# A change to a kernel

A Trainium2 kernel in raw Bass. Each change is traced through the code before it is run; then its result is given, and at the end why.

## The inputs

From the reference program:

~~~python
D_MODEL = 1024
BATCH = 1
SEQ = 512
DEPTH = 1
MLA_HEADS = 8
MLA_NOPE = 64
MLA_ROPE = 32
MLA_V = 64
MLA_QK = MLA_NOPE + MLA_ROPE
MLA_Q_RANK = 384
MLA_KV_RANK = 256
ROPE_THETA = 10000.0
NSA_HEADS = 8
NSA_KV_HEADS = 2
NSA_GROUP = NSA_HEADS // NSA_KV_HEADS
NSA_HEAD_DIM = 64
N_BRANCH = 3
CMP_BLOCK = 32
CMP_STRIDE = 16
CMP_HIDDEN = 128
SEL_BLOCK = 64
SEL_TOP_N = 16
WINDOW = 512
FORCE_SCORE = 1e4
REL_BUCKETS = 32
REL_MAX_DIST = 128
D_FF = 4 * D_MODEL
Q_BLOCK = 128
SEL_Q_BLOCK = 64
EPS = 1e-6
MLA_OUT = MLA_HEADS * MLA_V
NSA_OUT = NSA_HEADS * NSA_HEAD_DIM
MIX_WIDTH = MLA_OUT + NSA_OUT
IN_SPLIT_SIZES = (MLA_Q_RANK, MLA_KV_RANK, MLA_ROPE, NSA_HEADS * NSA_HEAD_DIM,
                  2 * N_BRANCH * NSA_KV_HEADS * NSA_HEAD_DIM, N_BRANCH * NSA_HEADS)
D_IN = sum(IN_SPLIT_SIZES)
kernel_name = "hymba_mla_nsa_hybrid_block"
_drawn_inputs = setup_inputs
def setup_inputs(seed: int = 0) -> dict:
    key = jax.random.key(seed)
    ks = jax.random.split(key, 21)
    L = DEPTH
    def nrm(k, shape, scale):
        return jax.random.normal(k, shape, jnp.float32) * scale
    def gain(k, shape):
        return 1.0 + 0.01 * jax.random.normal(k, shape, jnp.float32)
    return {
        "x": nrm(ks[0], (BATCH, SEQ, D_MODEL), 1.0),
        "ln1_g": gain(ks[1], (L, D_MODEL)),
        "w_in": nrm(ks[2], (L, D_MODEL, D_IN), D_MODEL ** -0.5),
        "mla_cq_norm_g": gain(ks[3], (L, MLA_Q_RANK)),
        "mla_ckv_norm_g": gain(ks[4], (L, MLA_KV_RANK)),
        "mla_w_uq": nrm(ks[5], (L, MLA_Q_RANK, MLA_HEADS * MLA_QK), MLA_Q_RANK ** -0.5),
        "mla_w_ukv": nrm(ks[6], (L, MLA_KV_RANK, MLA_HEADS * (MLA_NOPE + MLA_V)), MLA_KV_RANK ** -0.5),
        "mla_q_gain": gain(ks[7], (L, MLA_QK)),
        "mla_k_gain": gain(ks[8], (L, MLA_QK)),
        "nsa_q_gain": gain(ks[9], (L, NSA_HEAD_DIM)),
        "nsa_k_gain": gain(ks[10], (L, N_BRANCH, NSA_HEAD_DIM)),
        "nsa_cmp_pe": nrm(ks[11], (L, 2, CMP_BLOCK, NSA_HEAD_DIM), 0.1),
        "nsa_cmp_w1": nrm(ks[12], (L, 2, CMP_BLOCK * NSA_HEAD_DIM, CMP_HIDDEN), (CMP_BLOCK * NSA_HEAD_DIM) ** -0.5),
        "nsa_cmp_w2": nrm(ks[13], (L, 2, CMP_HIDDEN, NSA_HEAD_DIM), CMP_HIDDEN ** -0.5),
        "rel_bias": nrm(ks[14], (REL_BUCKETS, NSA_HEADS), 0.5),
        "grp_norm_mla": gain(ks[15], (L, MLA_OUT)),
        "grp_norm_nsa": gain(ks[16], (L, NSA_OUT)),
        "w_o": nrm(ks[17], (L, MIX_WIDTH, D_MODEL), MIX_WIDTH ** -0.5),
        "ln2_g": gain(ks[18], (L, D_MODEL)),
        "w_up": nrm(ks[19], (L, D_MODEL, D_FF), D_MODEL ** -0.5),
        "w_down": nrm(ks[20], (L, D_FF, D_MODEL), D_FF ** -0.5),
    }
def setup_inputs(seed=0):
    import zlib
    import numpy as np
    out = dict(_drawn_inputs(seed))
    spreads = {}
    factors = {'ln1_g': 4.749,
     'mla_cq_norm_g': 8.0,
     'mla_ckv_norm_g': 7.623,
     'mla_q_gain': 8.0,
     'mla_k_gain': 8.0,
     'nsa_q_gain': 8.0,
     'nsa_k_gain': 8.0,
     'grp_norm_mla': 8.0,
     'grp_norm_nsa': 8.0,
     'ln2_g': 7.643}
    for name, (base, spread) in spreads.items():
        noise = np.random.default_rng([zlib.crc32(name.encode()), seed]).standard_normal(out[name].shape)
        drawn = base * np.exp(spread * noise) if base else spread * noise
        out[name] = __import__('jax').numpy.asarray(drawn.astype(out[name].dtype))
    for name, factor in factors.items():
        out[name] = (out[name] * factor).astype(out[name].dtype)
    return out
~~~

## The kernel

This version passes the check below. Parts that the changes do not touch are left out, as marked.

~~~python
from contextlib import ExitStack
import concourse.bass as bass
import numpy as np
from concourse import mybir
F32 = mybir.dt.float32
F32R = mybir.dt.float32r
ALU = mybir.AluOpType
ACT = mybir.ActivationFunctionType
AX = mybir.AxisListType
P = 128
D_MODEL, SEQ, D_FF = 1024, 512, 4096
NT = SEQ // P
KD = D_MODEL // P
HEADS = 8
NOPE, ROPE, QK, VD = 64, 32, 96, 64
Q_RANK, KV_RANK = 384, 256
HD = 64
CMP_BLOCK, CMP_STRIDE, CMP_HIDDEN = 32, 16, 128
N_CMP = SEQ // CMP_STRIDE - 1
NC = 32
BUCKETS, MAX_DIST = 32, 128
EPS = 1e-6
MASKED = 1e30
LEAST = 1e29
_KV = Q_RANK + KV_RANK + ROPE + HEADS * HD
IN_BLOCKS = {
# ... lines 27 to 32 left out
BLOCK_COLS = {b: sum(n for _, n in cols) for b, cols in IN_BLOCKS.items()}
UP_HALF = D_FF // P // 2
RAW, RING = 3, 5
def weight_pieces():
    out = []
    def add(what, count, width, split=True, first=0):
        out.extend((what, i, width, split) for i in range(first, count))
# ... lines 40 to 49 left out
    for half in range(2):
# ... lines 51 to 54 left out
PIECES = weight_pieces()
PIECE_AT = {(what, i): n for n, (what, i, _, _) in enumerate(PIECES)}
SPLIT_AT = {n: m for m, n in enumerate(n for n, p in enumerate(PIECES) if p[3])}
SPLITS = list(SPLIT_AT)
NEAR = 640
FAR = SEQ + SEQ - CMP_STRIDE
FAR_LEAST = CMP_STRIDE * (NC - 1) + CMP_BLOCK - 1
VEC = NEAR + FAR
class Signal:
    def __init__(self, nc, ctx, name, known, step=1):
        self.sem = ctx.enter_context(nc.semaphore(name))
        self.name, self.known, self.step, self.count = name, known, step, 0
    def mark(self, key=0):
        self.count += self.step
        self.known[self.name, key] = self.count
        return self.sem, self.step
    def at(self, key=0):
        return self.sem, self.known.get((self.name, key), self.step)
UNITS = [("mla", t, h) for t in range(NT) for h in range(HEADS)]
N_MLA = len(UNITS)
for _b, _t in (("sel", 3), ("win", 3), ("sel", 2), ("win", 2), ("cmp", 3), ("sel", 1), ("cmp", 2), ("win", 1), ("cmp", 1),
               ("sel", 0), ("win", 0), ("cmp", 0)):
    UNITS += [(_b, _t, h) for h in range(1 if _b == "cmp" else HEADS)]
OUTS = list(dict.fromkeys(u[0:2] for u in UNITS))
QK_ROWS = [(b, t) for b in ("uq", "ukv") for t in range(NT)]
TURN_AT = {2: QK_ROWS[-2], 5: QK_ROWS[-1]}
PARTS = [o for o in OUTS if o[0] in ("win", "cmp")]
MIXES = [(0, t) for t in range(NT)] + [(1, t) for t in reversed(range(NT))]
WO_JOBS = [(g, t, c) for g, t in ((0, 0), (0, 1), (0, 2), (0, 3), (1, 3), (1, 2), (1, 1), (1, 0)) for c in range(2)]
WO_UNITS = [28, 28, 28, 28, 28, 30, 31, 31, 31, 32, 33, 34, 36, 37, 38, 41, 49, 50, 51, 52, 54, 55, 56, 57, 64, 65, 74, 75]
WO_AT = {}
for _n, _u in enumerate(WO_UNITS):
    WO_AT.setdefault(_u, []).append((*WO_JOBS[_n // 2], _n % 2))
LN2_AT = {3: (60, 66), 2: (62, None)}
WO_LAST = {0: NT - 1, 1: 0}
WO_SPLIT = {0: 2, 1: 3, 2: 5, 3: 9, 4: 9, 5: 42, 6: 44, 7: 44}
ROWS = [(b, t) for b in ("nq", "nkv", "cmp") for t in range(NT)]
def unit_of(row, piece_):
    return 2 * (4 * row + piece_) // 3
ROW_END = [unit_of(r, 3) for r in range(len(ROWS))]
PAIR_KEYS = {ROW_END[8 + t] + 1: t for t in range(NT)}
PAIR_QUERIES = {25: 3, N_MLA + 12: 2, N_MLA + 23: 1, N_MLA + 41: 0}
DENSE = [("cq", t) for t in range(NT)] + [("ckv", t) for t in range(NT)]
DENSE += [("uq", t, c) for t in range(NT) for c in range(2)]
DENSE += [("ukv", t, c) for t in range(NT) for c in range(2)]
DENSE += [("nq", t) for t in range(NT)] + [("nkv", t) for t in range(NT)] + [("cmp", t) for t in range(NT)]
DENSE += [("wo", *job) for job in WO_JOBS]
for _h in range(2):
    DENSE += [("up", _h, f) for f in range(UP_HALF)]
    DENSE += [("down", _h, c, i) for c in range(2) for i in range(UP_HALF // 2)]
def last_user(piece):
    what, i, _, _ = PIECES[piece]
    if what in ("uq", "ukv"):
        return (what, NT - 1, 1)
    if what == "wo":
        return ("wo", i // 4, WO_LAST[i // 4], i // 2 % 2)
    if what[0] == "up":
        return (*what, i)
    if what[0] == "down":
        return (*what, i)
    return (what, NT - 1)
SPLIT_AFTER, SPLIT_AT_UNIT = {}, {}
_early = (("cq", NT - 1), ("ckv", NT - 1), ("uq", NT - 1, 1), ("ukv", NT - 1, 1))
for _m, _n in enumerate(SPLITS[RING:]):
    _g = last_user(SPLITS[_m])
    _what = PIECES[_n][0]
    if _what == "wo":
        SPLIT_AT_UNIT.setdefault(N_MLA + WO_SPLIT[PIECES[_n][1]], []).append(_n)
    elif _g == ("wo", 0, NT - 1, 1):
        SPLIT_AT_UNIT.setdefault(N_MLA + 58, []).append(_n)
# ... lines 125 to 130 left out
def out_of(n):
    return OUTS.index(UNITS[n][0:2])
CONST_AT, _at = {}, 0
for _name, _n in (("ident", P), ("mask", SEQ), ("rope", NT * 64), ("g_q", QK), ("g_k", QK), ("g_nq", HD), ("g_nk", 3 * HD),
                  ("pe", 2 * CMP_BLOCK // 2), ("w2", 2 * HD), ("rel", HEADS)):
    if _name == "rel":
        CONST_LOADED = _at
    CONST_AT[_name] = (_at, _n)
    _at += _n
CONST_COLS = _at
def build(nc, a, out, known):
    with ExitStack() as ctx:
        base = (nc.sbuf_base + 63) // 64 * 64
        top = [base]
        def place(name, cols, dt=F32, at=None, parts=P):
            off = top[0] if at is None else at
            if at is None:
                top[0] += cols * 4
            assert off + cols * 4 <= nc.sbuf_usable_end, (name, off)
            return nc.alloc_sbuf_tensor_at(name, [parts, cols], dt, offset=off)[:, :]
        def psum(name):
            return ctx.enter_context(nc.psum_tensor(name, [P, 512], F32))[:, :]
        def signal(name, step=1):
            return Signal(nc, ctx, name, known, step)
# ... lines 155 to 158 left out
        act_hi = place("act_hi", KD * SEQ, F32R).rearrange("p (k s) -> p k s", k=KD)
        act_lo = place("act_lo", KD * SEQ, F32R).rearrange("p (k s) -> p k s", k=KD)
# ... lines 161 to 218 left out
        gain_ln2 = place("gain_ln2", D_MODEL, at=r_nk)
# ... lines 220 to 228 left out
        def const(name, parts=P):
            at, n = CONST_AT[name]
            return consts[0:parts, at:at + n]
# ... lines 232 to 234 left out
        def stat(n):
            stat_at[0] += n
            assert stat_at[0] <= 384
            return stats[:, stat_at[0] - n:stat_at[0]]
# ... lines 239 to 247 left out
        D, T, S, O = banks[0:2], banks[2:4], banks[4:6], banks[6:8]
        TD = T + D
# ... lines 250 to 264 left out
        summed, scaled, turn_lo = signal("summed"), signal("scaled"), signal("turn_lo")
# ... lines 266 to 271 left out
        vec_dram = nc.dram_tensor("bias_by_distance", [HEADS, VEC], F32, kind="Internal").ap()
        def bank_of(kind, key):
            return known.get(("bank", kind, key), 0)
        def raw_free(n):
            what, i, _, split = PIECES[n]
            if split:
                return lo_done.at(n)
            return turned.at(("hid", i // 2)) if i % 2 else taps_used.at(n)
        def used_by(n):
            what, i, _, _ = PIECES[n]
            last = {"uq": Q_RANK // P, "ukv": KV_RANK // P, "wo": 2}.get(what, 4)
            if what[0] == "up":
                return dense_done.at((*what, i))
            if what[0] == "down":
                return mixed.at((*what, NT - 1)) if i == UP_HALF // 2 - 1 else piece_used.at(n)
            if i % last < last - 1:
                return piece_used.at(n)
            return dense_done.at(last_user(n))
        def up_bank(half, f):
            return ((S + O) if half == 0 else (D + T))[f % 4]
        def down_banks(half, c):
            return (D + T) if (half + c) % 2 == 0 else (S + O)
        def backwards(tiles):
            return tiles[:, :, ::-1]
# ... lines 296 to 298 left out
            def load_x(t):
                sp.dma_start(x[:, t, :], a["x"][t * P:(t + 1) * P, :]).then_inc(*x_in[t].mark())
# ... lines 301 to 315 left out
        def _(pool):
# ... lines 317 to 320 left out
            pool.dma_start(onehot, a["onehot"]).then_inc(*onehot_in.mark("table"))
            def rsqrt(key, out_, in_, width, after=None):
                pool.tensor_scalar(in_, in_, 1.0 / width, EPS, ALU.mult, ALU.add).then_inc(*pool_step.mark(("ms", key)))
                pool.wait_ge(*pool_step.at(("ms", key)))
                n = in_.shape[1]
                pool.tensor_tensor(out_, in_, half_neg[0:in_.shape[0], 0:n], ALU.pow).then_inc(*rsqrt_done.mark(key))
# ... lines 327 to 350 left out
            def head_rsqrt(name, t):
                b = t % 2
                ss, rs = ss_row[:, 8 * b:8 * b + 8], rs_row[:, 8 * b:8 * b + 8]
                pool.wait_ge(*summed.at((name, t)))
                if name == "ukv":
                    pool.tensor_scalar(ss, ss, ss_kr[:, t:t + 1], 1.0, ALU.add, ALU.mult).then_inc(*pool_step.mark(("kr", t)))
                    pool.wait_ge(*pool_step.at(("kr", t)))
                rsqrt((name, t), rs, ss, QK)
# ... lines 359 to 380 left out
            pool.wait_ge(*dense_done.at(("ukv", NT - 1, 1)))
            pool.dma_start(bias, bass.AP(vec_dram.tensor, 0, [[1, P], [VEC, HEADS], [1, SEQ]])).then_inc(*bias_in.mark())
            for b in ("nq", "nkv"):
                for t in range(NT):
# ... lines 385 to 408 left out
            def sum_branches(kind, t):
                if kind == "cmp":
                    pool.wait_ge(*o_summed.at(("win", t)))
                pool.wait_ge(*dve_step.at(("o", kind, t)))
                pool.tensor_tensor(o_nsa[:, t % 2, :], o_nsa[:, t % 2, :], raw_row[:, PARTS.index((kind, t)) % 2, :], ALU.add).then_inc(*o_summed.mark((kind, t)))
            pool.wait_ge(*pair_lo.at(("k", NT - 1)))
            pool.dma_start(gain_ln2, a["gain_ln2"]).then_inc(*gain2_in.mark())
            pool.wait_ge(*gaing_in.at())
            for t in range(NT):
# ... lines 418 to 427 left out
            def ln2_rsqrt(t):
                pool.wait_ge(*squares.at(("ln2", t)))
                rsqrt(("ln2", t), rs_ln[:, t:t + 1], ss_ln[:, t:t + 1], D_MODEL)
            mix_row_of(1, 1)
# ... lines 432 to 437 left out
        def _(act):
            act.dma_start(gain_ln1, a["gain_ln1"]).then_inc(*gain1_in.mark())
            act.dma_start(ident, a["consts"][:, 0:P]).then_inc(*ident_in.mark())
            def split_hi(n):
                m, width = SPLIT_AT[n], PIECES[n][2]
                act.wait_ge(*raw_in[n % RAW].at(n))
                if m >= RING:
                    act.wait_ge(*used_by(SPLITS[m - RING]))
                act.activation(w_hi[:, m % RING, 0:width], raw[:, n % RAW, 0:width], ACT.Copy).then_inc(*hi_done.mark(n))
            def after(group):
                for n in SPLIT_AFTER.get(group, ()):
                    split_hi(n)
            def to_hi(key, dst, cols, width):
                act.wait_ge(*turned.at(key))
                src = TD[bank_of("T", key)][:, 0:cols * width].rearrange("p (k s) -> p k s", k=cols)
                if key[0] == "mix":
                    src = backwards(src)
                act.activation(dst, src, ACT.Copy).then_inc(*turn_hi.mark(key))
            def ln1_square(t):
                act.wait_ge(*x_in[t].at())
                if t:
                    act.wait_ge(*squares.at(("ln1", t - 1)))
                act.activation(ln_sq, x[:, t, :], ACT.Square, accum_out=ss_ln[:, t:t + 1]).then_inc(*squares.mark(("ln1", t)))
            def ln1_his(t):
                for half in range(2):
                    to_hi(("ln1", t, half), act_hi[:, 4 * half:4 * half + 4, t * P:(t + 1) * P], 4, P)
# ... lines 464 to 498 left out
            def turned_out(name, t, half):
                key = (name, t, half)
                act.wait_ge(*turned.at(key))
                src = TD[bank_of("T", key)][0:QK, :].rearrange("p (h s) -> p h s", h=4)
                if name == "uq":
                    src = backwards(src)
                dst = m_q[0:QK, t, 4 * half:4 * half + 4, :] if name == "uq" else m_k[0:QK, 4 * half:4 * half + 4, t * P:(t + 1) * P]
                act.activation(dst, src, ACT.Copy).then_inc(*copied.mark(("turned", key)))
# ... lines 507 to 533 left out
            def exp_unit(n):
                kind, t, h = UNITS[n]
                nk = 2 * P if kind == "cmp" else (t + 1) * P
                act.wait_ge(*lows.at(n))
                if n >= 2:
                    act.wait_ge(*turned.at(("p", n - 2)))
                if kind == "cmp":
                    act.activation(p_buf[:, n % 2, 0:nk], s_buf[:, n % 2, 0:nk], ACT.Exp, scale=-1.0).then_inc(*probs.mark(n))
                else:
                    m, d = (h + 8 * out_of(n)) % 16, h + 8 * (out_of(n) % 4)
                    act.activation(p_buf[:, n % 2, 0:nk], s_buf[:, n % 2, 0:nk], ACT.Exp, scale=-1.0,
                                   bias=neg_max[:, m:m + 1], accum_out=den[:, d:d + 1]).then_inc(*probs.mark(n))
            def pt_out(n):
                kind, t, h = UNITS[n]
                nk = 2 * P if kind == "cmp" else (t + 1) * P
                act.wait_ge(*turned.at(("p", n)))
                if n >= 2:
                    act.wait_ge(*mixed.at(n - 2))
                act.activation(pt_buf[:, n % 2, 0:nk], TD[bank_of("T", ("p", n))][:, 0:nk], ACT.Copy).then_inc(*act_pt.mark(n))
            def row_in(key):
# ... lines 554 to 571 left out
                else:
# ... lines 573 to 576 left out
                    act.activation(two_b(raw_row[:, j, :]), src[:, :, 0, :], ACT.Copy).then_inc(*copied.mark(key))
            def unit_step(n, last):
                if n - 3 >= 0 and (n - 3) % 2 == 0:
                    pt_out(n - 3)
                if n - 1 >= 0 and n - 1 < last:
                    exp_unit(n - 1)
            def pair_his(n):
# ... lines 584 to 592 left out
                if n in PAIR_QUERIES:
                    t = PAIR_QUERIES[n]
                    dst = q_pairs[t % 2]
                    if n >= N_MLA:
                        act.wait_ge(*(mixed.at(N_MLA - 1) if t == 2 else scores.at(UNITS.index(("win", t + 2, HEADS - 1)))))
                    act.wait_ge(*dve_step.at(("turned", ("nq", t))))
                    act.activation(dst[0:64, 0:4, :], n_q[0:64, :, t * P:(t + 1) * P], ACT.Copy)
# ... lines 600 to 613 left out
            def top_taps(t):
                act.wait_ge(*turned.at(("taps", t)))
                bank = TD[bank_of("T", ("taps", t))][:, 0:2 * P].rearrange("p (j s) -> p j s", j=2)
                for i in range(2):
                    act.activation(tap_planes[0:HD, 2 * i:2 * i + 2, t * P:(t + 1) * P], bank[HD * i:HD * i + HD, :, :],
                                   ACT.Copy).then_inc(*copied.mark(("taps", t, i)))
            def mix_square(g, t):
                src = o_mla[:, t, :] if g == 0 else o_nsa[:, t % 2, :]
                i = MIXES.index((g, t))
                if i:
                    act.wait_ge(*squares.at(("mix", *MIXES[i - 1])))
                act.activation(square, src, ACT.Square, accum_out=ss_mix[:, g * NT + t:g * NT + t + 1]).then_inc(*squares.mark(("mix", g, t)))
# ... lines 626 to 630 left out
                if n == N_MLA:
                    row_in(ROWS[-1])
                    pair_his(n)
            def ln_square(t):
                act.wait_ge(*x2_done.at((1, t, 1)))
                if t < NT - 1:
                    act.wait_ge(*squares.at(("ln2", t + 1)))
                act.activation(ln2_sq, x[:, t, :], ACT.Square, accum_out=ss_ln[:, t:t + 1]).then_inc(*squares.mark(("ln2", t)))
            def ln_his(t):
                for half in range(2):
                    to_hi(("ln2", t, half), act_hi[:, 4 * half:4 * half + 4, t * P:(t + 1) * P], 4, P)
            last = len(UNITS)
            for n in range(N_MLA, last + 3):
                if n - 3 >= N_MLA and (n - 3) % 2 == 0:
                    pt_out(n - 3)
                if n - 1 >= N_MLA and n - 1 < last:
                    exp_unit(n - 1)
                u = n - N_MLA
                if u:
                    pair_his(n)
                if u in (1, 3, 5, 7):
                    top_taps(u // 2)
                if u in (6, 8, 10, 12):
                    act.wait_ge(*o_used.at(("mla", u // 2 - 3)))
                    mix_square(0, u // 2 - 3)
                if u in (15, 19):
                    kv = (u - 15) // 4
                    act.wait_ge(*dve_step.at(("z", kv)))
                    act.activation(z_buf[:, 1, kv, :], z_buf[:, 0, kv, :], ACT.Exp, scale=-1.0).then_inc(*exp_small.mark(kv))
                if u in (20, 22, 24, 26):
                    t = u // 2 - 10
                    to_hi(("mix", 0, t), act_hi[:, 0:4, t * P:(t + 1) * P], 4, P)
                done = n - 5
                if done >= N_MLA and (done < last) and UNITS[done][0] == "cmp" and UNITS[done][1] > 0:
                    t = UNITS[done][1]
                    act.wait_ge(*o_summed.at(("cmp", t)))
                    mix_square(1, t)
                done = n - 10
                if done >= N_MLA and UNITS[done][0] == "cmp":
                    t = UNITS[done][1]
                    to_hi(("mix", 1, t), act_hi[:, 4:8, t * P:(t + 1) * P], 4, P)
                for m in SPLIT_AT_UNIT.get(n, ()):
                    split_hi(m)
                for t in (3, 2):
                    if u == LN2_AT[t][0]:
                        ln_square(t)
            ln_his(3)
            act.wait_ge(*o_used.at(("cmp", 0)))
            mix_square(1, 0)
            ln_square(1)
            to_hi(("mix", 1, 0), act_hi[:, 4:8, 0:P], 4, P)
            ln_his(2)
            ln_square(0)
            ln_his(1)
            after(("wo", 1, 0, 0))
            ln_his(0)
            after(("wo", 1, 0, 1))
            for half in range(2):
                for f in range(UP_HALF):
                    key = ("up", half, f)
                    act.wait_ge(*dense_done.at(key))
                    if f >= 2 or half:
                        act.wait_ge(*sq_done.at((half, f - 2) if f >= 2 else (0, UP_HALF - 2 + f)))
                    act.activation(relu_b[:, f % 2, :], up_bank(half, f), ACT.Relu).then_inc(*relu_done.mark((half, f)))
                    after(key)
                    act.wait_ge(*sq_done.at((half, f)))
# ... lines 697 to 701 left out
        def _(dve):
            def split_lo(n):
                m, width = SPLIT_AT[n], PIECES[n][2]
                dve.wait_ge(*hi_done.at(n))
                dve.tensor_tensor(w_lo[:, m % RING, 0:width], raw[:, n % RAW, 0:width],
                                  w_hi[:, m % RING, 0:width].bitcast(F32), ALU.subtract).then_inc(*lo_done.mark(n))
            def after(group):
                for n in SPLIT_AFTER.get(group, ()):
                    split_lo(n)
            def to_lo(key, dst, hi, cols):
                dve.wait_ge(*turn_hi.at(key))
                src = TD[bank_of("T", key)][:, 0:cols * P].rearrange("p (k s) -> p k s", k=cols)
                if key[0] == "mix":
                    src = backwards(src)
                dve.tensor_tensor(dst, src, hi.bitcast(F32), ALU.subtract).then_inc(*turn_lo.mark(key))
            def ln_rows(t, name, gain):
                dve.wait_ge(*rsqrt_done.at((name, t)))
                rows_ = ln_row if name == "ln1" else ln2_row
                before = t - 2 if name == "ln1" else t + 2
                if before in range(NT):
                    dve.wait_ge(*turned.at((name, before, 1)))
                dve.scalar_tensor_tensor(rows_[:, t % 2, :], x[:, t, :], rs_ln[:, t:t + 1], gain, ALU.mult, ALU.mult).then_inc(*scaled.mark((name, t)))
            def ln_lows(t, name):
                for half in range(2):
                    to_lo((name, t, half), act_lo[:, 4 * half:4 * half + 4, t * P:(t + 1) * P],
                          act_hi[:, 4 * half:4 * half + 4, t * P:(t + 1) * P], 4)
# ... lines 728 to 744 left out
                dve.tensor_copy(bias_vec[:, lo:hi], TD[bank_of("T", ("vec", j))][0:8, 0:hi - lo]).then_inc(*dve_step.mark(f"vec{j}"))
            def latent_row(name, t):
                lo, hi, c = (0, Q_RANK, t) if name == "cq" else (Q_RANK, Q_RANK + KV_RANK, NT + t)
                dve.wait_ge(*rsqrt_done.at((name, t)))
                dve.wait_ge(*copied.at((name, t)))
                dve.scalar_tensor_tensor(c_row[:, t, lo:hi], c_row[:, t, lo:hi], rs_c[:, c:c + 1], gain_c[:, lo:hi],
                                         ALU.mult, ALU.mult).then_inc(*scaled.mark((name, t)))
# ... lines 752 to 763 left out
            def head_sums(name, t):
                n = QK if name == "uq" else NOPE
                if name == "uq":
                    to_lo(("ckv", t), c_lo[:, 3:5, t * P:(t + 1) * P], c_hi[:, 3:5, t * P:(t + 1) * P], 2)
                after((name, t, 0))
                dve.wait_ge(*squares.at((name, t, 1)))
                dve.tensor_reduce(ss_row[:, 8 * (t % 2):8 * (t % 2) + 8], qk_sq[:, 0:HEADS * n].rearrange("p (h n) -> p h n", h=HEADS),
                                  AX.X, ALU.add).then_inc(*summed.mark((name, t)))
                after((name, t, 1))
# ... lines 773 to 799 left out
            def low_unit(n):
# ... lines 801 to 806 left out
                if kind == "cmp":
# ... lines 808 to 814 left out
                    dve.wait_ge(*dve_step.at(("c1", t)))
                    dve.tensor_scalar(nm, nm, LEAST, None, ALU.min).then_inc(*dve_step.mark(("c2", t)))
                    dve.wait_ge(*dve_step.at(("c2", t)))
                    dve.tensor_tensor(s3, s3, nm.unsqueeze(2).to_broadcast([P, HEADS, NC]), ALU.subtract).then_inc(*lows.mark(n))
# ... lines 819 to 823 left out
            def pt_out(n):
                kind, t, h = UNITS[n]
                nk = 2 * P if kind == "cmp" else (t + 1) * P
                dve.wait_ge(*turned.at(("p", n)))
                if n >= 2:
                    dve.wait_ge(*mixed.at(n - 2))
                dve.tensor_copy(pt_buf[:, n % 2, 0:nk], TD[bank_of("T", ("p", n))][:, 0:nk]).then_inc(*dve_pt.mark(n))
            def out_row(kind, t):
                m = OUTS.index((kind, t))
                bank = O[m % 2].rearrange("p (h n) -> p h n", h=HEADS)
                d, r = den[:, 8 * (m % 4):8 * (m % 4) + 8], rden[:, 8 * (m % 4):8 * (m % 4) + 8]
                n = max(i for i, u in enumerate(UNITS) if u[0] == kind and u[1] == t)
                dve.wait_ge(*probs.at(n))
                if kind == "cmp":
                    dve.wait_ge(*dve_step.at(("den", t)))
                dve.tensor_scalar(d, d, 1e-30, None, ALU.max).then_inc(*dve_step.mark(("d1", kind, t)))
                dve.wait_ge(*dve_step.at(("d1", kind, t)))
                dve.reciprocal(r, d).then_inc(*dve_step.mark(("d2", kind, t)))
                dve.wait_ge(*dve_step.at(("d2", kind, t)))
                if kind != "mla":
                    j = ("cmp", "sel", "win").index(kind)
                    dve.tensor_tensor(r, r, gates[:, t, 8 * j:8 * j + 8], ALU.mult).then_inc(*dve_step.mark(("d3", kind, t)))
                    dve.wait_ge(*dve_step.at(("d3", kind, t)))
                rb = r.unsqueeze(2).to_broadcast([P, HEADS, HD])
                dve.wait_ge(*mixed.at(n))
                if kind == "mla":
                    dve.tensor_tensor(o_mla[:, t, :].rearrange("p (h n) -> p h n", h=HEADS), bank, rb, ALU.mult).then_inc(*o_used.mark((kind, t)))
                elif kind == "sel":
                    if t < 2:
                        dve.wait_ge(*mix_done.at((1, t + 2)))
                    dve.tensor_tensor(o_nsa[:, t % 2, :].rearrange("p (h n) -> p h n", h=HEADS), bank, rb, ALU.mult).then_inc(*o_used.mark((kind, t)))
                else:
                    i = PARTS.index((kind, t))
                    tmp = raw_row[:, i % 2, :]
                    if i >= 2 and PARTS[i - 2][1]:
                        dve.wait_ge(*o_summed.at(PARTS[i - 2]))
                    elif i >= 2:
                        dve.wait_ge(*o_used.at(PARTS[i - 2]))
                    dve.tensor_tensor(tmp.rearrange("p (h n) -> p h n", h=HEADS), bank, rb, ALU.mult).then_inc(*dve_step.mark(("o", kind, t)))
                    if t == 0:
                        dve.wait_ge(*dve_step.at(("o", kind, t)))
                        dve.wait_ge(*o_used.at(("sel" if kind == "win" else "win", t)))
                        dve.tensor_tensor(o_nsa[:, t % 2, :], o_nsa[:, t % 2, :], tmp, ALU.add).then_inc(*o_used.mark((kind, t)))
            def nsa_sum(key):
                b, t = key
                n = 8 if b == "nq" else 4
                dve.wait_ge(*squares.at(key))
                dve.tensor_reduce(ss_row[:, 8 * (t % 2):8 * (t % 2) + n], square[:, 0:n * HD].rearrange("p (h n) -> p h n", h=n),
                                  AX.X, ALU.add).then_inc(*summed.mark(key))
# ... lines 873 to 894 left out
            def nsa_turned(key):
                b, t = key
                k = 4 if b == "nq" else 2
                dve.wait_ge(*turned.at(key))
                dst = (n_q if b == "nq" else n_k)[:, :, t * P:(t + 1) * P]
                src = TD[bank_of("T", key)][:, 0:k * P].rearrange("p (k s) -> p k s", k=k)
                dve.tensor_copy(dst, backwards(src) if b == "nq" else src).then_inc(*dve_step.mark(("turned", key)))
            def gate_row(t):
                dve.wait_ge(*copied.at(("cmp", t)))
                g = gates[:, t, :]
                dve.tensor_scalar(g, g, 1.0, None, ALU.add).then_inc(*dve_step.mark(("g0", t)))
                dve.wait_ge(*dve_step.at(("g0", t)))
                dve.reciprocal(g, g).then_inc(*dve_step.mark(("g1", t)))
# ... lines 908 to 955 left out
            def low_taps(t):
                bank = TD[bank_of("T", ("taps", t))][:, 0:2 * P].rearrange("p (j s) -> p j s", j=2)
                lo = int(t == 0)
                for i in range(2):
                    dve.wait_ge(*copied.at(("taps", t, i)))
                    dve.tensor_copy(tap_planes[HD:P, 2 * i:2 * i + 2, t * P - 1 + lo:(t + 1) * P - 1],
                                    bank[HD * i:HD * i + HD, :, lo:]).then_inc(*dve_step.mark(("taps", t, i)))
            def mix_lows(g, t):
                at = (slice(None), slice(4 * g, 4 * g + 4), slice(t * P, (t + 1) * P))
                to_lo(("mix", g, t), act_lo[at], act_hi[at], 4)
            def compress(u):
# ... lines 967 to 974 left out
                    dve.tensor_copy(gates, TD[bank_of("T", "gates")][:, 0:NT * 24].rearrange("p (t n) -> p t n", t=NT)).then_inc(*dve_step.mark("gates"))
# ... lines 976 to 981 left out
                    dve.tensor_copy(bias_c[:, :, g, :], TD[bank_of("T", ("bc", g))].rearrange("p (t n) -> p t n", t=NT)).then_inc(*dve_step.mark(("bc", g)))
# ... lines 983 to 985 left out
                if u in (14, 18):
# ... lines 987 to 990 left out
                    dve.wait_ge(*dve_step.at(("pe", kv)))
                    dve.tensor_scalar(z_buf[:, 0, kv, :], bank[:, 0:2 * N_CMP], pe_col[:, kv:kv + 1], None, ALU.add).then_inc(*dve_step.mark(("z", kv)))
                if u in (16, 21):
                    kv = (u - 16) // 5
                    dve.wait_ge(*exp_small.at(kv))
                    e = z_buf[:, 1, kv, :]
                    dve.tensor_scalar(e, e, 1.0, None, ALU.add).then_inc(*dve_step.mark(("e1", kv)))
                    dve.wait_ge(*dve_step.at(("e1", kv)))
                    dve.reciprocal(z_buf[:, 2, kv, :], e).then_inc(*dve_step.mark(("e2", kv)))
# ... lines 1000 to 1032 left out
            def residual(g, t, c):
                dve.wait_ge(*dense_done.at(("wo", g, t, c)))
                if g:
                    dve.wait_ge(*x2_done.at((0, t, c)))
                xs = x[:, t, 512 * c:512 * c + 512]
                dve.tensor_tensor(xs, D[bank_of("D", ("wo", g, t, c))], xs, ALU.add).then_inc(*x2_done.mark((g, t, c)))
            last = len(UNITS)
            dve.wait_ge(*bias_in.at())
            for n in range(N_MLA, last + 9):
                if n - 3 >= N_MLA and n - 3 < last and (n - 3) % 2 == 1:
                    pt_out(n - 3)
                if n < last:
                    low_unit(n)
                compress(n - N_MLA)
                if n > N_MLA + 1:
                    pair_los(n)
                if n - 1 >= N_MLA and n - 1 < last and UNITS[n - 1][0] == "cmp":
                    t, m = UNITS[n - 1][1], out_of(n - 1)
                    dve.wait_ge(*probs.at(n - 1))
                    dve.tensor_reduce(den[:, 8 * (m % 4):8 * (m % 4) + 8], p_buf[:, (n - 1) % 2, 0:256].rearrange("p (h c) -> p h c", h=HEADS),
                                      AX.X, ALU.add).then_inc(*dve_step.mark(("den", t)))
                done = n - 5
                if done >= N_MLA and done < last:
                    kind, t, h = UNITS[done]
                    if kind == "cmp" or h == HEADS - 1:
                        out_row(kind, t)
                for m in SPLIT_AT_UNIT.get(n, ()):
                    split_lo(m)
                if n == last + 4:
                    ln_lows(3, "ln2")
                for g, t, c, j in WO_AT.get(n - N_MLA, ()):
                    if j:
                        residual(g, t, c)
                done = n - 11
                if done >= N_MLA and done < last and UNITS[done][0] == "cmp":
                    mix_lows(1, UNITS[done][1])
                for t in (3, 2):
                    if n - N_MLA == LN2_AT[t][1]:
                        dve.wait_ge(*gain2_in.at())
                        ln_rows(t, "ln2", gain_ln2)
            dve.wait_ge(*rsqrt_done.at(("mix", 1, 0)))
            dve.wait_ge(*turned.at(("mix", 1, 2)))
            dve.scalar_tensor_tensor(mix_row[:, 1, :], o_nsa[:, 0, :], rs_mix[:, NT:NT + 1], gain_grp[:, 512:1024],
                                     ALU.mult, ALU.mult).then_inc(*mixed_last.mark())
            ln_rows(2, "ln2", gain_ln2)
            mix_lows(1, 0)
            ln_rows(1, "ln2", gain_ln2)
            residual(1, 0, 0)
            residual(1, 0, 1)
            ln_lows(2, "ln2")
            ln_lows(1, "ln2")
            ln_rows(0, "ln2", gain_ln2)
            after(("wo", 1, 0, 0))
            ln_lows(0, "ln2")
            after(("wo", 1, 0, 1))
            for half in range(2):
                for f in range(UP_HALF):
                    dve.wait_ge(*relu_done.at((half, f)))
                    if f >= 2 or half:
                        dve.wait_ge(*a_lo_done.at((half, f - 2) if f >= 2 else (0, UP_HALF - 2 + f)))
                    dve.tensor_tensor(sq_b[:, f % 2, :], relu_b[:, f % 2, :], relu_b[:, f % 2, :], ALU.mult).then_inc(*sq_done.mark((half, f)))
                    after(("up", half, f))
                    dve.wait_ge(*a_hi_done.at((half, f)))
                    dve.tensor_tensor(a_lo[:, f, :], sq_b[:, f % 2, :], a_hi[:, f, :].bitcast(F32), ALU.subtract).then_inc(*a_lo_done.mark((half, f)))
                for c in range(2):
                    for i in range(UP_HALF // 2):
                        after(("down", half, c, i))
                    for t in range(NT):
                        dve.wait_ge(*mixed.at(("down", half, c, t)))
                        xs = x[:, t, 512 * c:512 * c + 512]
                        if half:
                            dve.wait_ge(*x2_done.at(("part", c, t)))
                        done = y_done.mark((t, c)) if half else x2_done.mark(("part", c, t))
                        dve.tensor_tensor(xs, down_banks(half, c)[t], xs, ALU.add).then_inc(*done)
        @block.tensor
        def _(pe):
            bank_users = {"D": [], "T": []}
            def take(kind, key, freed_by):
                users = bank_users[kind]
                if len(users) >= 2:
                    sig, k = users[-2]
                    pe.wait_ge(*sig.at(k))
                known["bank", kind, key] = len(users) % 2
                users.append((sig_key := freed_by))
                return (D if kind == "D" else T)[(len(users) - 1) % 2]
            def three(dst, act_cols, n, w_cols, start, stop):
                a_h, a_l = act_cols
                w_h, w_l = w_cols
                pe.matmul(dst, a_h, w_h, start=start, stop=False)
                pe.matmul(dst, a_h, w_l, start=False, stop=False)
                return pe.matmul(dst, a_l, w_h, start=False, stop=stop)
            def piece(what, i):
                n = PIECE_AT[what, i]
                pe.wait_ge(*lo_done.at(n))
                m = SPLIT_AT[n] % RING
                return w_hi[:, m, :], w_lo[:, m, :]
            def used(ins, what, i):
                ins.then_inc(*piece_used.mark(PIECE_AT[what, i]))
            def turn(key, tiles, freed_by, kind="T", step=P):
                bank = take(kind, key, freed_by)
                if kind == "D":
                    known["bank", "T", key] = 2 + known["bank", "D", key]
                for i, tile in enumerate(tiles):
                    k, m = tile.shape
                    ins = pe.transpose(bank[0:m, i * step:i * step + k], tile, ident[0:k, 0:k])
                ins.then_inc(*turned.mark(key))
            def turn_ln(name, t):
                pe.wait_ge(*scaled.at((name, t)))
                rows_ = ln_row if name == "ln1" else ln2_row
                for half in range(2):
                    turn((name, t, half), [rows_[:, t % 2, (4 * half + k) * P:(4 * half + k + 1) * P] for k in range(4)],
                         (turn_lo, (name, t, half)))
            def project(block_, t, pieces=range(4)):
                n = BLOCK_COLS[block_]
                key = (block_, t)
                if pieces[0] == 0:
                    take("D", key, (copied, key))
                dst = D[known["bank", "D", key]][:, 0:n]
                if block_ == "cq":
                    pe.wait_ge(*turn_lo.at(("ln1", t, 1)))
                for i in pieces:
                    h, l = piece(block_, i)
                    for j in range(2):
                        k = 2 * i + j
                        ins = three(dst, (act_hi[:, k, t * P:(t + 1) * P], act_lo[:, k, t * P:(t + 1) * P]), n,
                                    (h[:, j * n:(j + 1) * n], l[:, j * n:(j + 1) * n]), k == 0, k == KD - 1)
                    if i < 3 and t == NT - 1:
                        used(ins, block_, i)
                if pieces[-1] == 3:
                    ins.then_inc(*dense_done.mark(key))
            def expand(name, t, c):
                k0, kn, w = (0, 3, 4 * QK) if name == "uq" else (3, 2, 4 * (NOPE + VD))
                key = (name, t, c)
                dst = take("D", key, (copied, key))[:, 0:w]
                pe.wait_ge(*turn_lo.at(("cq" if name == "uq" else "ckv", t)))
                for k in range(kn):
                    h, l = piece(name, k)
                    ins = three(dst, (c_hi[:, k0 + k, t * P:(t + 1) * P], c_lo[:, k0 + k, t * P:(t + 1) * P]), w,
                                (h[:, c * w:(c + 1) * w], l[:, c * w:(c + 1) * w]), k == 0, k == kn - 1)
                    if t == NT - 1 and c == 1 and k < kn - 1:
                        used(ins, name, k)
                ins.then_inc(*dense_done.mark(key))
            def turn_heads(name, t):
                pe.wait_ge(*roped.at((name, t)))
                for half in range(2):
                    turn((name, t, half), [qk_out[:, (4 * half + h) * QK:(4 * half + h + 1) * QK] for h in range(4)],
                         (copied, ("turned", (name, t, half))))
# ... lines 1180 to 1193 left out
            def turn_latent(name, t):
                lo, n = (0, 3) if name == "cq" else (Q_RANK, 2)
                pe.wait_ge(*scaled.at((name, t)))
                turn((name, t), [c_row[:, t, lo + k * P:lo + (k + 1) * P] for k in range(n)], (turn_lo, (name, t)))
# ... lines 1198 to 1207 left out
            def score_unit(n):
# ... lines 1209 to 1211 left out
                if n >= 2:
                    pe.wait_ge(*(dve_step.at(("c0", UNITS[n - 2][1])) if UNITS[n - 2][0] == "cmp" else lows.at(n - 2)))
                if kind == "mla":
                    if h % 4 == 0:
# ... lines 1216 to 1232 left out
            def turn_unit(n):
                kind, t, h = UNITS[n]
                pe.wait_ge(*probs.at(n))
                count = 2 if kind == "cmp" else t + 1
                turn(("p", n), [p_buf[:, n % 2, j * P:(j + 1) * P] for j in range(count)], (act_pt if n % 2 == 0 else dve_pt, n))
# ... lines 1238 to 1254 left out
            def turn_nsa(key):
                b, t = key
                pe.wait_ge(*scaled.at(key))
                turn(key, [o_nsa[:, t % 2, k * P:(k + 1) * P] for k in range(4 if b == "nq" else 2)], (dve_step, ("turned", key)))
# ... lines 1259 to 1273 left out
            def turn_taps(t):
                turn(("taps", t), [raw_cmp[:, t, j * P:(j + 1) * P] for j in range(2)], (dve_step, ("taps", t, 1)), kind="D")
# ... lines 1276 to 1291 left out
            def turn_mix(g, t):
                pe.wait_ge(*(mixed_last.at() if (g, t) == (1, 0) else mix_done.at((g, t))))
                turn(("mix", g, t), [mix_row[:, MIXES.index((g, t)) % 2, k * P:(k + 1) * P] for k in range(4)],
                     (turn_lo, ("mix", g, t)), kind="D")
# ... lines 1296 to 1329 left out
            def project_out(g, t, c, j):
                key = ("wo", g, t, c)
                if j == 0:
                    take("D", key, (x2_done, (g, t, c)))
                    pe.wait_ge(*turn_lo.at(("mix", g, t)))
                dst = D[known["bank", "D", key]]
                i = 4 * g + 2 * c + j
                h, l = piece("wo", i)
                for k in range(2):
                    chunk = 4 * g + 2 * j + k
                    ins = three(dst, (act_hi[:, chunk, t * P:(t + 1) * P], act_lo[:, chunk, t * P:(t + 1) * P]), 512,
                                (h[:, k * 512:(k + 1) * 512], l[:, k * 512:(k + 1) * 512]), j == 0 and k == 0, j == 1 and k == 1)
                if j:
                    ins.then_inc(*dense_done.mark(key))
                elif t == WO_LAST[g]:
                    used(ins, "wo", i)
            last = len(UNITS)
            pe.wait_ge(*dve_step.at(("turned", ROWS[7])))
            for n in range(N_MLA, last + 10):
                if n < last:
                    if UNITS[n] == ("cmp", NT - 1, 0):
                        pe.wait_ge(*dve_step.at("k_cmp"))
                    score_unit(n)
                compress(n - N_MLA)
                if n - 2 >= N_MLA and n - 2 < last:
                    turn_unit(n - 2)
                if n - 4 >= N_MLA and n - 4 < last:
                    mix_unit(n - 4)
                if n - 9 >= N_MLA and n - 9 < last and UNITS[n - 9][0] == "cmp":
                    turn_mix(1, UNITS[n - 9][1])
                for job in WO_AT.get(n - N_MLA, ()):
                    project_out(*job)
                if n == last + 3:
                    turn_ln("ln2", 3)
            def up(half, f, cols):
                dst = up_bank(half, f)[:, cols]
                h, l = piece(("up", half), f)
                for k in range(KD):
                    ws = slice(k * P, (k + 1) * P)
                    pe.matmul(dst, h[:, ws], act_hi[:, k, cols], start=k == 0, stop=False)
                    pe.matmul(dst, h[:, ws], act_lo[:, k, cols], start=False, stop=False)
                    ins = pe.matmul(dst, l[:, ws], act_hi[:, k, cols], start=False, stop=k == KD - 1)
                return ins
            for c in range(2):
                for j in range(2):
                    project_out(1, 0, c, j)
            for t in (2, 1):
                turn_ln("ln2", t)
            pe.wait_ge(*turn_lo.at(("ln2", 1, 1)))
            up(0, 0, slice(P, SEQ))
            up(0, 1, slice(P, SEQ))
            turn_ln("ln2", 0)
            pe.wait_ge(*turn_lo.at(("ln2", 0, 1)))
            for f in range(2):
                up(0, f, slice(0, P)).then_inc(*dense_done.mark(("up", 0, f)))
            for half in range(2):
                for f in range(2 * (1 - half), UP_HALF):
                    if f >= 4:
                        pe.wait_ge(*relu_done.at((half, f - 4)))
                    elif half:
                        pe.wait_ge(*x2_done.at(("part", 0, f)))
                    up(half, f, slice(0, SEQ)).then_inc(*dense_done.mark(("up", half, f)))
                for c in range(2):
                    for i in range(UP_HALF // 2):
                        h, l = piece(("down", half, c), i)
                        for t in range(NT):
                            dst = down_banks(half, c)[t]
                            if i == 0 and (half or c):
                                if c == 1:
                                    pe.wait_ge(*relu_done.at((half, UP_HALF - 4 + t)))
# ... lines 1400 to 1411 left out
def t5_bucket(dist):
    n = np.maximum(dist, 0)
    exact = BUCKETS // 2
    large = np.log(np.maximum(n, 1).astype(np.float32) / np.float32(exact)) / np.float32(np.log(MAX_DIST / exact))
    large = np.minimum(exact + (large * np.float32(BUCKETS - exact)).astype(np.int32), BUCKETS - 1)
    return np.where(n < exact, n, large)
# ... lines 1418 to 1420 left out
    half = ROPE // 2
# ... lines 1422 to 1430 left out
    return np.eye(P, dtype=np.float32), mask, rope.reshape(P, -1), onehot
def kernel(**inputs):
# ... lines 1433 to 1470 left out
    for _ in range(2):
        nc = bacc.Bacc("TRN2", target_bir_lowering=False, num_devices=1)
        ins = {k: nc.dram_tensor(k, x.shape, mybir.dt.from_np(x.dtype), kind="ExternalInput").ap() for k, x in arrays.items()}
        out = nc.dram_tensor("y", (SEQ, D_MODEL), F32, kind="ExternalOutput").ap()
# ... lines 1475 to 1478 left out
~~~

## The check

Each version is built for the chip and then run in the instruction-level simulator with its race detector on. The run must end, and the outputs must be finite and agree with the reference within bounds. A version can fail by a data race, a semaphore race, a deadlock, NaN or inf, wrong values, a read of memory that it has not written, or a refusal by the build. The simulator fills memory that was never written with NaN and refuses most reads of bytes that still belong to an earlier tile.

## Change 1, to the kernel above

~~~diff
--- before.py
+++ after.py
@@ -81,13 +81,13 @@
 PARTS = [o for o in OUTS if o[0] in ("win", "cmp")]
 MIXES = [(0, t) for t in range(NT)] + [(1, t) for t in reversed(range(NT))]
 WO_JOBS = [(g, t, c) for g, t in ((0, 0), (0, 1), (0, 2), (0, 3), (1, 3), (1, 2), (1, 1), (1, 0)) for c in range(2)]
-WO_UNITS = [28, 28, 28, 28, 28, 30, 31, 31, 31, 32, 33, 34, 36, 37, 38, 41, 49, 50, 51, 52, 54, 55, 56, 57, 64, 65, 74, 75]
+WO_UNITS = [28, 28, 28, 28, 31, 31, 31, 32, 33, 33, 34, 34, 36, 37, 38, 41, 49, 50, 51, 52, 54, 56, 56, 57, 64, 68, 70, 72]
 WO_AT = {}
 for _n, _u in enumerate(WO_UNITS):
     WO_AT.setdefault(_u, []).append((*WO_JOBS[_n // 2], _n % 2))
-LN2_AT = {3: (60, 66), 2: (62, None)}
+LN2_AT = {3: (56, 60, 62), 2: (62, 66, 69)}
 WO_LAST = {0: NT - 1, 1: 0}
-WO_SPLIT = {0: 2, 1: 3, 2: 5, 3: 9, 4: 9, 5: 42, 6: 44, 7: 44}
+WO_SPLIT = {0: 4, 1: 4, 2: 5, 3: 9, 4: 10, 5: 43, 6: 44, 7: 44}
 ROWS = [(b, t) for b in ("nq", "nkv", "cmp") for t in range(NT)]
 def unit_of(row, piece_):
     return 2 * (4 * row + piece_) // 3
@@ -640,8 +640,8 @@
                 for half in range(2):
                     to_hi(("ln2", t, half), act_hi[:, 4 * half:4 * half + 4, t * P:(t + 1) * P], 4, P)
             last = len(UNITS)
-            for n in range(N_MLA, last + 3):
-                if n - 3 >= N_MLA and (n - 3) % 2 == 0:
+            for n in range(N_MLA, last + 6):
+                if n - 3 >= N_MLA and n - 3 < last and (n - 3) % 2 == 0:
                     pt_out(n - 3)
                 if n - 1 >= N_MLA and n - 1 < last:
                     exp_unit(n - 1)
@@ -666,7 +666,7 @@
                     act.wait_ge(*o_summed.at(("cmp", t)))
                     mix_square(1, t)
                 done = n - 10
-                if done >= N_MLA and UNITS[done][0] == "cmp":
+                if done >= N_MLA and UNITS[done][0] == "cmp" and UNITS[done][1]:
                     t = UNITS[done][1]
                     to_hi(("mix", 1, t), act_hi[:, 4:8, t * P:(t + 1) * P], 4, P)
                 for m in SPLIT_AT_UNIT.get(n, ()):
@@ -674,12 +674,12 @@
                 for t in (3, 2):
                     if u == LN2_AT[t][0]:
                         ln_square(t)
-            ln_his(3)
+                    if u == LN2_AT[t][2]:
+                        ln_his(t)
             act.wait_ge(*o_used.at(("cmp", 0)))
             mix_square(1, 0)
             ln_square(1)
             to_hi(("mix", 1, 0), act_hi[:, 4:8, 0:P], 4, P)
-            ln_his(2)
             ln_square(0)
             ln_his(1)
             after(("wo", 1, 0, 0))
@@ -1058,8 +1058,6 @@
                         out_row(kind, t)
                 for m in SPLIT_AT_UNIT.get(n, ()):
                     split_lo(m)
-                if n == last + 4:
-                    ln_lows(3, "ln2")
                 for g, t, c, j in WO_AT.get(n - N_MLA, ()):
                     if j:
                         residual(g, t, c)
@@ -1070,16 +1068,16 @@
                     if n - N_MLA == LN2_AT[t][1]:
                         dve.wait_ge(*gain2_in.at())
                         ln_rows(t, "ln2", gain_ln2)
+                    if n - N_MLA == LN2_AT[t][2]:
+                        ln_lows(t, "ln2")
             dve.wait_ge(*rsqrt_done.at(("mix", 1, 0)))
             dve.wait_ge(*turned.at(("mix", 1, 2)))
             dve.scalar_tensor_tensor(mix_row[:, 1, :], o_nsa[:, 0, :], rs_mix[:, NT:NT + 1], gain_grp[:, 512:1024],
                                      ALU.mult, ALU.mult).then_inc(*mixed_last.mark())
-            ln_rows(2, "ln2", gain_ln2)
             mix_lows(1, 0)
             ln_rows(1, "ln2", gain_ln2)
             residual(1, 0, 0)
             residual(1, 0, 1)
-            ln_lows(2, "ln2")
             ln_lows(1, "ln2")
             ln_rows(0, "ln2", gain_ln2)
             after(("wo", 1, 0, 0))
@@ -1136,12 +1134,12 @@
                     k, m = tile.shape
                     ins = pe.transpose(bank[0:m, i * step:i * step + k], tile, ident[0:k, 0:k])
                 ins.then_inc(*turned.mark(key))
-            def turn_ln(name, t):
+            def turn_ln(name, t, kind="T"):
                 pe.wait_ge(*scaled.at((name, t)))
                 rows_ = ln_row if name == "ln1" else ln2_row
                 for half in range(2):
                     turn((name, t, half), [rows_[:, t % 2, (4 * half + k) * P:(4 * half + k + 1) * P] for k in range(4)],
-                         (turn_lo, (name, t, half)))
+                         (turn_lo, (name, t, half)), kind=kind)
             def project(block_, t, pieces=range(4)):
                 n = BLOCK_COLS[block_]
                 key = (block_, t)
@@ -1343,6 +1341,15 @@
                     ins.then_inc(*dense_done.mark(key))
                 elif t == WO_LAST[g]:
                     used(ins, "wo", i)
+            def up(half, f, cols):
+                dst = up_bank(half, f)[:, cols]
+                h, l = piece(("up", half), f)
+                for k in range(KD):
+                    ws = slice(k * P, (k + 1) * P)
+                    pe.matmul(dst, h[:, ws], act_hi[:, k, cols], start=k == 0, stop=False)
+                    pe.matmul(dst, h[:, ws], act_lo[:, k, cols], start=False, stop=False)
+                    ins = pe.matmul(dst, l[:, ws], act_hi[:, k, cols], start=False, stop=k == KD - 1)
+                return ins
             last = len(UNITS)
             pe.wait_ge(*dve_step.at(("turned", ROWS[7])))
             for n in range(N_MLA, last + 10):
@@ -1359,25 +1366,20 @@
                     turn_mix(1, UNITS[n - 9][1])
                 for job in WO_AT.get(n - N_MLA, ()):
                     project_out(*job)
-                if n == last + 3:
-                    turn_ln("ln2", 3)
-            def up(half, f, cols):
-                dst = up_bank(half, f)[:, cols]
-                h, l = piece(("up", half), f)
-                for k in range(KD):
-                    ws = slice(k * P, (k + 1) * P)
-                    pe.matmul(dst, h[:, ws], act_hi[:, k, cols], start=k == 0, stop=False)
-                    pe.matmul(dst, h[:, ws], act_lo[:, k, cols], start=False, stop=False)
-                    ins = pe.matmul(dst, l[:, ws], act_hi[:, k, cols], start=False, stop=k == KD - 1)
-                return ins
+                for t in (3, 2):
+                    if n - N_MLA == LN2_AT[t][2]:
+                        turn_ln("ln2", t, kind="D")
+                if n == last + 6:
+                    pe.wait_ge(*turn_lo.at(("ln2", 2, 1)))
+                    for f in range(2):
+                        up(0, f, slice(2 * P, SEQ))
             for c in range(2):
                 for j in range(2):
                     project_out(1, 0, c, j)
-            for t in (2, 1):
-                turn_ln("ln2", t)
+            turn_ln("ln2", 1)
             pe.wait_ge(*turn_lo.at(("ln2", 1, 1)))
-            up(0, 0, slice(P, SEQ))
-            up(0, 1, slice(P, SEQ))
+            up(0, 0, slice(P, 2 * P))
+            up(0, 1, slice(P, 2 * P))
             turn_ln("ln2", 0)
             pe.wait_ge(*turn_lo.at(("ln2", 0, 1)))
             for f in range(2):
~~~

### Trace

1. Hunks in order.
 a. `WO_UNITS`, `LN2_AT`, `WO_SPLIT`: trips at which wo jobs, ln2 square/rows/turns and wo splits run; D banks, `x2_done`, w_hi/w_lo ring.
 b. ACT loop range `last + 6`, guard on `pt_out`.
 c. ACT `to_hi(("mix",1,t))` skips t=0.
 d. ACT `ln_his(3)` and `ln_his(2)` move into the loop at `LN2_AT[t][2]`.
 e. DVE `ln_lows(3)` leaves trip last+4; `ln_lows(t)` joins at `[2]`; `ln_rows(2)` and `ln_lows(2)` leave the tail.
 f. PE `turn_ln` gains `kind`; D is used for t=3 and 2.
 g. PE `up` is defined earlier; at `n == last + 6` columns 2P:SEQ of f=0,1 are computed, and the tail keeps P:2P and 0:P.

2. Trip numbers, with u = n − 32. sel3 is u 0-7, win3 8-15, sel2 16-23, win2 24-31, cmp3 32, sel1 33-40, cmp2 41, win1 42-49, cmp1 50, sel0 51-58, win0 59-66, cmp0 67. So last is u=68. ACT now runs to u=73, DVE to 76, PE to 77; last+6 is u=74.

3. Wo jobs, new list: (1,3,0) at 49/50, (1,3,1) at 51/52, (1,2,0) at 54/56, (1,2,1) at 56/57, (1,1,0) at 64/68, (1,1,1) at 70/72. The four (1,0,·) halves stay after the PE loop. At u=56 the list order closes (1,2,0) before it opens (1,2,1).

4. Do the D takes stay sound with ln2 turns among them? Late sequence: W121 (56), M11 (59), L3h0 and L3h1 (62), W110 (64), L2h0 and L2h1 (69), W111 (70), M10 (76). Each waits on `users[-2]`. L3h0 waits `x2_done(1,2,1)`, DVE u=57. L3h1 waits `turn_lo` of mix(1,1), DVE u=61. W110 waits L3h0's `turn_lo`, DVE u=62. L2h1 waits `x2_done(1,1,0)`, DVE u=68, whose matmuls closed at PE u=68. W111 waits L2h0's `turn_lo`, DVE u=69. `known["bank","T",key] = 2 + known["bank","D",key]` points ACT and DVE at D through `TD = T + D`. These close.

5. Does u=62 cross-wait? PE's `turn_ln` waits `scaled(ln2,3)`, DVE u=60. That waits the Pool rsqrt, fed by ACT's `ln_square(3)` at u=56, which waits `x2_done((1,3,1))`, DVE u=52. ACT's `ln_his(3)` at u=62 waits PE u=62; PE's score, turn and mix work there needs only ACT trips up to 61 and DVE trips up to 61. DVE u=62 then runs `ln_lows(3)`. At u=69: `ln_rows(2)` ran at DVE u=66, fed by `ln_square(2)` at ACT u=62; PE turns at 69, ACT copies at 69, DVE subtracts at 69. No cycle among the printed lines. The Pool's order of `ln2_rsqrt(2)` against the rsqrt for mix(1,0) is left out; were the latter first, u=66 would lock. That is not guessed at.

6. Does `ln_his` overwrite act_hi too early? For t=3 the last reader is wo (1,3,1), PE u=52; for t=2 it is (1,2,1), u=57. ACT waits on `turned`, incremented by later TensorE instructions, and the Trainium skill's TensorE page states that matmuls start and complete in program order. Closed. The addresses of ln2_row and ln2_sq are left out, so whether rows written at u=60 and u=66 alias a live buffer cannot be told.

7. ACT tail trips: `pt_out(n-3)` is now bounded by last, so u=66 is copied at trip 69 and the DVE handles 67 at trip 70. cmp0 at `n-10` would need u=77, beyond ACT's range, so the tail still copies mix(1,0) exactly once.

8. The new `up` at u=74:
 `pe.wait_ge(*turn_lo.at(("ln2", 2, 1)))` is met by DVE u=69. Then `for f in range(2): up(0, f, slice(2 * P, SEQ))`. The banks are S[0] and S[1]; the last score unit was u=67, and the score results were consumed before `probs(67)`, which PE awaited at u=69. The bank side is sound. `up` starts with `piece(("up", half), f)`, which does `pe.wait_ge(*lo_done.at(n))`. Are both weight pieces split by then?

9. Ring residency: `RING` is 5. After the loop PE still runs `project_out(1, 0, c, j)` with `i = 4 * g + 2 * c + j`, that is wo pieces 4, 5, 6 and 7. Those four must stay in the ring until then. One slot is left, yet u=74 needs up pieces 0 and 1, six pieces in five slots. So at least one up piece has to await a wo piece freed only after the loop.

10. Which waits does that meet? The middle of `weight_pieces` is left out, but wo 0-7 followed by up 0 agrees with the printed schedule: up 0 takes wo 3's slot, whose `last_user` is `("wo", 0, 3, 1)`, giving `SPLIT_AT_UNIT` N_MLA+58. So f=0 is ready at u=58. Up 1 takes wo 4's slot; `last_user` gives `("wo", 1, WO_LAST[1], 0)` = ("wo",1,0,0), the group that ACT and DVE serve in `after(("wo", 1, 0, 0))` past their loops. There `split_hi` runs `act.wait_ge(*used_by(SPLITS[m - RING]))`. For wo 4, `i % last` = 0 < 1 returns `piece_used.at(n)`, marked only by `used(ins, "wo", i)` in `project_out(1,0,0,0)`, after PE's loop.

11. Following it: PE u=74, f=0 runs its matmuls; f=1 waits `lo_done` of up 1. DVE issues that split after the tail's `mix_lows(1, 0)`, which waits `turn_hi` of mix(1,0). ACT issues that after `turned` of mix(1,0), which PE produces in `turn_mix(1, 0)` at u=76. ACT's own `split_hi` sits later still and also needs `piece_used` of wo 4. PE executes in order and is parked at u=74, so neither u=76 nor the post-loop project_out is reached. Could some other increment satisfy it? `lo_done` counts one per split in program order, and the split before up 1 leaves the count one short. In the earlier version both `up` calls came after the four `project_out(1, 0, c, j)` calls and the wo 4 release, so the cycle did not exist.

12. WO_SPLIT: wo 0 and 1 at u=4, wo 4 at u=10, wo 5 at 43. First reads are at u=28 and u=49/50, so these are ample. ACT and DVE use the same table and the same order.

13. Weighing: the D bank rotation and the ln2 moves hold on the printed lines. The wait for up piece 1 at PE u=74 depends on PE's own later instructions at u=76 and after the loop, on every schedule. An alias of the moved ln2 rows is only possible and lies in unseen lines. The forecast is that the kernel stops with PE waiting for `lo_done`, ACT for `turned` of mix(1,0), and DVE for that chain.

Verdict before the run: it deadlocks (chance of passing: 4 in 100).

### Result

The version deadlocked.

~~~text
DeadlockException: Deadlock detected!
simulate(): machine quiescent with 44 timeline(s) still parked — deadlock:
  core 0 I-1563: parked on SemWait { wait: SyncWait { sync_type: semaphore, id: 123, ant_name: Some("turned"), wait_mode: sem_ge_imm, wait_value: Some(169), wait_reg: None }, receive_overhead_ns: 8 }
  core 0 I-196: parked on SemWait { wait: SyncWait { sync_type: semaphore, id: 119, ant_name: Some("lo_done"), wait_mode: sem_ge_imm, wait_value: Some(35), wait_reg: None }, receive_overhead_ns: 0 }
  core 0 I-3034: parked on SemWait { wait: SyncWait { sync_type: semaphore, id: 131, ant_name: Some("turn_hi"), wait_mode: sem_ge_imm, wait_value: Some(28), wait_reg: None }, receive_overhead_ns: 7 }
  core 0 I-5898: parked on SemWait { wait: SyncWait { sync_type: semaphore, id: 119, ant_name: Some("lo_done"), wait_mode: sem_ge_imm, wait_value: Some(35), wait_reg: None }, receive_overhead_ns: 29 }
[cut]
~~~

## Trying a fix

Steps 9 to 11 found this fault. Counting the pieces likely gives up 0 `lo_done` 34 and up 1 the 35 waited for; `turn_hi` 28 is mix(1,0), and `turned` 169 its likely PE transpose. Only f=0 can run at u=74; f=1 needs a place after `turn_ln("ln2", 1)`.

~~~diff
--- before.py
+++ after.py
@@ -1372,6 +1372,5 @@
                 if n == last + 6:
                     pe.wait_ge(*turn_lo.at(("ln2", 2, 1)))
-                    for f in range(2):
-                        up(0, f, slice(2 * P, SEQ))
+                    up(0, 0, slice(2 * P, SEQ))
             for c in range(2):
                 for j in range(2):
@@ -1380,5 +1379,5 @@
             pe.wait_ge(*turn_lo.at(("ln2", 1, 1)))
             up(0, 0, slice(P, 2 * P))
-            up(0, 1, slice(P, 2 * P))
+            up(0, 1, slice(P, SEQ))
             turn_ln("ln2", 0)
             pe.wait_ge(*turn_lo.at(("ln2", 0, 1)))
~~~

PE passes u=74 with up piece 0, reaches `turn_mix(1, 0)` and the four `project_out` calls, and asks for up piece 1 only after `turn_ln("ln2", 1)`, which DVE's `ln_lows(1, "ln2")` needs before that split. Every column of both banks is still computed once. The stop with `turn_hi` at 28 shows DVE past both moved `ln_lows`, so the Pool order held. What remains is a hidden alias of the moved rows in left-out lines. Chance of passing: 86 in 100.

The patched version passed the check.

The run confirms that the wait for up piece 1 was the only deadlock, and that no fault hidden behind it reaches the check; the patched version was not run on a chip. The patch cures the fault. It gives up the early matmuls of f=1 at u=74 and keeps those of f=0. The tries read "`turn_hi` 28 is mix(1,0)" and DVE past both moved `ln_lows` from a count that includes left-out lines, so both are only likely.

## Why change 1 failed

The rule comes from the code: a wait must not need a later instruction of its own stream. Before the change, `up(0, 1, slice(P, SEQ))` stood after the four `project_out` calls and the turn of ln2 for t=1, so PE had already issued all that the release of wo 4's slot and the split behind it need.

A chip would hang too (not run): the Trainium skill's hang page lists unsatisfiable semaphore waits as a cause.

The trace in hindsight. The forecast of a deadlock was right. Steps 9 to 11 decided it. Step 10 rested on the left-out middle of `weight_pieces`; the printed `lo_done` value agrees with its order, and so does the pass of the patched version. Step 5 left the Pool order of `ln2_rsqrt(2)` open, and step 6 the aliasing of the moved ln2 rows. The patched version keeps those moves and passes, which shows that the order does not lock and settles the aliasing for the simulator. Neither is a second fault.

To carry over. When a matmul is moved earlier on PE, count the weight pieces that come before its own in ring order and are still to be read after it, plus its own, against the ring's slots, and check that the release its piece waits for does not come from a later PE instruction, nor from another engine's work that itself waits for one.
